# A change to a kernel

A Trainium2 kernel in raw Bass. Each change is traced through the code before it is run; then its result is given, and at the end why.

## The inputs

From the reference program:

~~~python
D_MODEL = 1024
BATCH = 1
SEQ = 256
DEPTH = 1
DEC_BATCH = 1
DEC_SEQ = 1024
PAST_LEN = 128
N_META = 16
D_MIX = D_MODEL
D_POOL = D_MIX // 4
POOL_WINDOWS = (2, 4, 8, 16)
N_POOL_GROUPS = len(POOL_WINDOWS)
D_POOL_GROUP = D_POOL // N_POOL_GROUPS
D_MLSTM = D_MIX - D_POOL
N_HEADS = 4
HEAD_DIM = D_MLSTM // N_HEADS
CHUNK = 64
CONV_K = 3
N_GATE = 4 * N_HEADS
N_IN = D_POOL + 4 * D_MLSTM + N_GATE
N_EXPERTS = 16
CAPACITY_FACTOR = 2
D_FF = D_MODEL
EPS = 1e-6
NEG = -1e30
kernel_name = "hybrid_pool_mlstm_ec_encoder"
_drawn_inputs = setup_inputs
def setup_inputs(seed: int = 0) -> dict:
    key = jax.random.key(seed)
    ks = jax.random.split(key, 20)
    f32 = jnp.float32
    nrm = lambda k, s, sc: jax.random.normal(k, s, f32) * sc
    gate_base = jnp.array([0.0, 0.0, 3.0, 3.0], f32)[None, :, None]
    return {
        "x_prompt": nrm(ks[0], (BATCH, SEQ, D_MODEL), 1.0),
        "x_sample": nrm(ks[1], (DEC_BATCH, DEC_SEQ, D_MODEL), 1.0),
        "meta_tokens": nrm(ks[2], (N_META, D_MODEL), 1.0),
        "norm1_g": 1.0 + nrm(ks[3], (DEPTH, D_MODEL), 0.02),
        "w_in": nrm(ks[4], (DEPTH, D_MODEL, N_IN), D_MODEL ** -0.5),
        "conv_w": nrm(ks[5], (DEPTH, CONV_K, 2 * D_MLSTM), CONV_K ** -0.5),
        "conv_b": nrm(ks[6], (DEPTH, 2 * D_MLSTM), 0.01),
        "gate_b": gate_base + nrm(ks[7], (DEPTH, 4, N_HEADS), 0.3),
        "pool_w": nrm(ks[8], (DEPTH, N_POOL_GROUPS, D_POOL_GROUP, D_POOL_GROUP), D_POOL_GROUP ** -0.5),
        "pool_scale": 1.0 + nrm(ks[9], (DEPTH, D_POOL), 0.02),
        "mh_norm_g": 1.0 + nrm(ks[10], (DEPTH, D_MLSTM), 0.02),
        "w_out": nrm(ks[11], (DEPTH, D_MIX, D_MODEL), D_MIX ** -0.5),
        "norm2_g": 1.0 + nrm(ks[12], (DEPTH, D_MODEL), 0.02),
        "w_router": nrm(ks[13], (DEPTH, D_MODEL, N_EXPERTS), D_MODEL ** -0.5),
        "w_gate": nrm(ks[14], (DEPTH, N_EXPERTS, D_MODEL, D_FF), D_MODEL ** -0.5),
        "w_up": nrm(ks[15], (DEPTH, N_EXPERTS, D_MODEL, D_FF), D_MODEL ** -0.5),
        "w_down": nrm(ks[16], (DEPTH, N_EXPERTS, D_FF, D_MODEL), D_FF ** -0.5),
        "final_g": 1.0 + nrm(ks[17], (D_MODEL,), 0.02),
    }
def setup_inputs(seed=0):
    import zlib
    import numpy as np
    out = dict(_drawn_inputs(seed))
    spreads = {}
    factors = {'norm1_g': 3.059,
     'conv_b': 37.131,
     'pool_scale': 4.212,
     'mh_norm_g': 11.78,
     'norm2_g': 3.659,
     'final_g': 8.214}
    for name, (base, spread) in spreads.items():
        noise = np.random.default_rng([zlib.crc32(name.encode()), seed]).standard_normal(out[name].shape)
        drawn = base * np.exp(spread * noise) if base else spread * noise
        out[name] = __import__('jax').numpy.asarray(drawn.astype(out[name].dtype))
    for name, factor in factors.items():
        out[name] = (out[name] * factor).astype(out[name].dtype)
    return out
~~~

## The kernel

This version passes the check below. Parts that the changes do not touch are left out, as marked.

~~~python
import math
import numpy as np
import concourse.bass as bass
from concourse import mybir
from concourse.alu_op_type import AluOpType as ALU
from contextlib import ExitStack
F32 = mybir.dt.float32
BF16 = mybir.dt.bfloat16
U32 = mybir.dt.uint32
ACT = mybir.ActivationFunctionType
AX = mybir.AxisListType
P = 128
D = 1024
KT = D // P
N_META, PAD = 16, 48
SEQ_P, SEQ_S = 256, 1024
BOUND = PAD + N_META + SEQ_P
T = BOUND + PAD + N_META + SEQ_S
NT = T // P
BT = BOUND // P
REAL = ((PAD, BOUND), (BOUND + PAD, T))
D_POOL, D_ML = 256, 768
HD = 192
PAIR = 2 * HD
VW = HD + 1
NE = 16
CAP_P, CAP_S = 2 * 272 // NE, 2 * 1040 // NE
SLOTS = CAP_P + CAP_S
SB_ROWS = SLOTS - P
EPS = 1e-6
NEG = -1e30
LN_SCALE = math.log(HD ** -0.5)
CHUNKS = ((0, 512), (512, 1024), (1024, T))
BW = 32
# ... lines 35 to 41 stand in the diff
        o[name] = at
        at += n
    o["end"] = at
    return o
def bank_plan():
    keys = []
    for i in range(NT):
        keys += [("x", i, 0), ("x", i, 1)]
    keys += [("par",)]
    for i in range(NT + 1):
        if i < NT:
            keys.append(("g", i))
        if i:
            keys.append(("gt", i - 1))
# ... lines 56 to 69 stand in the diff
        if i == 0:
            keys += [("yT", 0, 0), ("yT", 0, 1)]
        if i < NT:
            keys += [("wo", i, 0), ("wo", i, 1)]
            if i + 1 < NT:
                keys += [("yT", i + 1, 0), ("yT", i + 1, 1)]
        if i:
            keys += [("tT", i - 1, 0), ("tT", i - 1, 1), ("lg", i - 1)]
    keys += [("af", g) for g in range(3)] + [("ix",)]
    plan, used = {}, [0, 0, 0]
    for n, key in enumerate(keys):
        used[n % 3] += 1
        plan[key] = (n % 3, used[n % 3])
# ... lines 83 to 85 left out
        self.eng, self.sem, self.n = eng, sem, 0
    def do(self, ins):
        ins.then_inc(self.sem, 1)
        self.n += 1
        return self.n
    def settle(self):
        self.eng.wait_ge(self.sem, self.n)
def encoder_program(nc, x_prompt, x_sample, meta, g1, w_in, conv_w, conv_b, gate_b, pool_w, pool_scale,
                    mh_g, w_out, g2, w_router, w_gate, w_up, w_down, final_g, rcount, y_prompt, y_sample):
    plan, off = bank_plan(), layout()
# ... lines 96 to 99 left out
    with ctx:
        def sb(name, shape, dt=F32):
            return ctx.enter_context(nc.sbuf_tensor(name, shape, dt))
        def sem(name):
            return ctx.enter_context(nc.semaphore(name))
        arena = sb("arena", [P, off["end"]])
        def area(name, n, parts=P, shift=0):
            a = off[name] + shift if isinstance(name, str) else name + shift
            return arena[0:parts, a:a + n]
# ... lines 109 to 113 left out
        par = sb("par", [P, 56])
        small = sb("small", [P, 96])
# ... lines 116 to 119 left out
        ps = [ctx.enter_context(nc.psum_tensor(f"bank{b}", [P, 512], F32)) for b in range(8)]
        hT = area("hT", KT * T).rearrange("p (k t) -> p k t", k=KT)
        qT = area("qT", 3 * T).rearrange("p (j t) -> p j t", j=3)
        kT = area("kT", 3 * T).rearrange("p (j t) -> p j t", j=3)
        qkT = (qT, kT)
        q1h = area("q1h", T)
        og = area("og", NT * PAIR).rearrange("p (i h d) -> p i h d", i=NT, h=2)
        v = area("v", NT * 2 * VW).rearrange("p (i h d) -> p i h d", i=NT, h=2)
        Cb = area("Cb", NT * 3 * VW).rearrange("p (i j d) -> p i j d", i=NT, j=3)
        Cf = area("Cf", 3 * VW).rearrange("p (j d) -> p j d", j=3)
        Wb = [area("W", KT * PAIR, shift=s * KT * PAIR).rearrange("p (k n) -> p k n", k=KT) for s in range(2)]
        Z = area("Z", 1424)
        negM = area("negM", T, NR)
        E = area("E", 512)
        Pm = area("Pm", 512)
        inter = area("inter", 4 * VW).rearrange("p (q d) -> p q d", q=4)
        num = area("num", 4 * VW).rearrange("p (q d) -> p q d", q=4)
        kw = area("kw", 2 * PAIR).rearrange("p (s h d) -> p s h d", s=2, h=2)
        hh = area("hh", 2 * PAIR).rearrange("p (s h d) -> p s h d", s=2, h=2)
# ... lines 139 to 146 stand in the diff
        prow = area("E", P, 48)
# ... lines 148 to 155 stand in the diff
        wout_in = sem("wout_in")
# ... lines 157 to 163 stand in the diff
        params_in = sem("params_in")
        prow_in, gw_in, gb_in = sem("prow_in"), sem("gw_in"), sem("gb_in")
        pool_par_in, mhg_in = sem("pool_par_in"), sem("mhg_in")
        zeroed = sem("zeroed")
        ident_done = sem("ident_done")
        masks_done = sem("masks_done")
        w_slot_in = [sem("w_slot0_in"), sem("w_slot1_in")]
        act_step, dve_step, pool_step = sem("act_step"), sem("dve_step"), sem("pool_step")
        rows_dve = sem("rows_dve")
        rows_act = sem("rows_act")
        rows_ready = sem("rows_ready")
        mixed_ready = sem("mixed_ready")
        pw_ready = sem("pw_ready")
        ypool_out = sem("ypool_out")
        centre_tap = sem("centre_tap")
# ... lines 179 to 185 stand in the diff
        y_scaled, y_out = sem("y_scaled"), sem("y_out")
        x_rows = {0: [(PAD, meta[:, :]), (64, x_prompt[0, 0:64, :])],
                  1: [(0, x_prompt[0, 64:192, :])],
# ... lines 189 to 197 stand in the diff
            return direction * BW + head
        def multiplied(eng, key):
            b, k = plan[key]
            eng.wait_ge(full[b], k)
        def read_out(eng, key):
            b, k = plan[key]
            eng.wait_ge(free[b], k)
        state_key = [k for p in range(2) for k in
                     [("cb1", p, i) for i in range(NT - 1, 0, -1)] + [("cf1", p, i) for i in range(NT)]]
# ... lines 207 to 213 stand in the diff
            def _(sp):
                w_view = w_in[0].rearrange("(k p) n -> p k n", p=P)
                def load_w(n):
                    c, w = w_blocks[n]
                    if n >= 2:
# ... lines 219 to 234 stand in the diff
                    for n, (what, d) in enumerate(((0, 0), (0, 1), (1, 0), (1, 1))):
                        src = gw[:, :, (2 * what + d) * 4:(2 * what + d) * 4 + 4]
                        c = what * NR + d * BW
                        sp.dma_start(Wg[:, :, c:c + 4], src).then_inc(gw_in, 16)
                        sp.dma_start(gb[d * BW:d * BW + 4, what:what + 1],
# ... lines 240 to 249 stand in the diff
                    sp.dma_start(psc[:, j, :], pool_scale[0:1, j * P:(j + 1) * P].to_broadcast([P, P])).then_inc(pool_par_in, 16)
                sp.dma_start(mhg, mh_g[0:1, 0:PAIR].to_broadcast([P, PAIR])).then_inc(mhg_in, 16)
# ... lines 252 to 262 stand in the diff
                                lo, hi = 4 * g, min(4 * g + 4, NT)
                                sp.dma_start(y_d[lo * P:hi * P, j * P:(j + 1) * P].rearrange("(i p) n -> p i n", p=P),
                                             ypool[:, 0:(hi - lo) * P].rearrange("p (i n) -> p i n", n=P)).then_inc(ypool_out, 16)
                    if n == 6:
                        sp.wait_ge(og_ready, NT)
                        sp.dma_start(mhg, mh_g[0:1, PAIR:D_ML].to_broadcast([P, PAIR])).then_inc(mhg_in, 16)
# ... lines 269 to 275 stand in the diff
                             area("og", NT * PAIR).rearrange("p (i n) -> p i n", i=NT)).then_inc(y_out, 16)
                sp.wait_ge(y_out, 32)
                sp.wait_ge(ypool_out, 96)
            @block.gpsimd
            def _(pool):
                st = Steps(pool, pool_step)
# ... lines 282 to 298 left out
                pool.tensor_tensor(pw[:, :, :], pw[:, :, :], psc[:, :, :], ALU.mult).then_inc(pw_ready, 1)
# ... lines 300 to 318 left out
                for p in range(2):
                    for i in range(NT):
# ... lines 321 to 323 left out
                        pool.tensor_tensor(og[:, i, :, :], og[:, i, :, :],
                                           mhg.rearrange("p (h d) -> p h d", h=2), ALU.mult).then_inc(og_ready, 1)
                    for i in range(NT):
                        pool.wait_ge(hh_ready, p * NT + i + 1)
                        pool.wait_ge(og_ready, p * NT + i + 1)
                        pool.tensor_tensor(og[:, i, :, :], og[:, i, :, :], hh[:, i % 2, :, :], ALU.mult).then_inc(y_raw, 1)
                    pool.wait_ge(rs_ready, p + 1)
                    pool.wait_ge(y_raw, (p + 1) * NT)
                    ogf = area("og", NT * PAIR).rearrange("p (n d) -> p n d", d=HD)
                    pool.tensor_tensor(ogf, ogf, ss_h[:, :].unsqueeze(2).to_broadcast([P, 2 * NT, HD]), ALU.mult).then_inc(y_scaled, 1)
            @block.scalar
            def _(act):
                st = Steps(act, act_step)
                def evac(key, out, src, func=ACT.Copy, **kw_):
                    b, k = plan[key]
# ... lines 339 to 353 stand in the diff
                evac(("par",), par[:, 0:48], lambda b: b[:, 0:48])
                for i in range(NT):
                    evac(("g", i), gtok[:, i, :], lambda b: b[:, 0:2 * NR])
                act.wait_ge(rows_dve, 1)
                st.do(act.activation(R[2], R[1], ACT.Abs))
                st.settle()
                st.do(act.activation(R[2], R[2], ACT.Exp, scale=-1.0))
                st.settle()
                act.activation(R[2], R[2], ACT.Ln, bias=1.0).then_inc(rows_act, 1)
                for j in range(2):
                    if j:
                        act.wait_ge(mixed_ready, 1)
                    for c, (lo, hi) in enumerate(CHUNKS):
                        b, k = plan[("u", j, c)]
                        act.wait_ge(full[b], k)
                        if j == 0 and c == 0:
                            act.wait_ge(zeroed, 3)
                        act.activation(U[:, 8 + lo:8 + hi], ps[b][:, 0:hi - lo], ACT.Copy).then_inc(free[b], 1)
# ... lines 372 to 387 left out
                def conv_centre(p, w, j):
# ... lines 389 to 391 left out
                    if n == 3:
                        b, k = plan[("po", 1, 2)]
                        act.wait_ge(full[b], k)
                    for c, (lo, hi) in enumerate(CHUNKS):
                        b, k = plan[("qk", p, w, j, c)]
                        act.wait_ge(full[b], k)
                        if n == 0 and c == 0:
                            act.wait_ge(zeroed, 4)
                        act.activation(Z[:, 1 + lo:1 + hi], ps[b][:, 0:hi - lo], ACT.Copy).then_inc(free[b], 1)
                    act.wait_ge(free[b], k)
                    ct = w * 6 + p * 3 + j
                    act.activation(qkT[w][:, j, :], Z[:, 1:1 + T], ACT.Identity, scale=par[:, 12 + ct:13 + ct],
                                   bias=par[:, 36 + ct:37 + ct]).then_inc(centre_tap, 1)
                def silu(p, w, j):
                    n = (p * 2 + w) * 3 + j
                    act.wait_ge(taps_done, n + 1)
                    if w == 0 and j == 1:
# ... lines 409 to 412 left out
                        act.memzero(qT[64:P, 1, :]).then_inc(silu_done, 1)
                    else:
                        act.activation(qkT[w][:, j, :], qkT[w][:, j, :], ACT.Silu).then_inc(silu_done, 1)
                def weigh_keys(key, p, i, d, n):
                    b, k = plan[key]
                    act.wait_ge(full[b], k)
# ... lines 419 to 423 left out
                    last.then_inc(free[b], 1)
                def decays(p, i, n):
                    act.wait_ge(full[3], n + 1)
                    if n:
                        read_out(act, ("S", (n - 1) // NT, (n - 1) % NT))
                    for q, (d, h) in enumerate(ORDER):
                        r = row(d, 2 * p + h)
                        last = act.activation(E[:, q * P:(q + 1) * P], ps[3][:, q * P:(q + 1) * P], ACT.Exp,
                                              bias=cols[:, i, 3, r:r + 1])
                    last.then_inc(free[3], 1)
                def square_hh(p, i):
# ... lines 435 to 437 left out
                    for h in range(2):
                        act.wait_ge(hh_sq, 2 * (p * NT + i) + h) if p + i + h else None
                        act.activation(junk_h, hh[:, i % 2, h, :], ACT.Square, accum_out=ss_h[:, 2 * i + h:2 * i + h + 1]).then_inc(hh_sq, 1)
                for p in range(2):
                    for w in range(2):
                        for j in range(3):
                            conv_centre(p, w, j)
# ... lines 445 to 450 stand in the diff
                                act.wait_ge(full[b], k)
                                if n:
                                    act.wait_ge(ypool_out, 16 * n)
                                wd = 512 if n % 3 < 2 else (NT - 8) * P
                                act.activation(ypool[:, 0:wd], ps[b][:, 0:wd], ACT.Copy).then_inc(free[b], 1)
                    if p == 0:
                        for i in range(NT):
                            evac(("rc", i), cols[:, i, :, :], lambda b: b[:, 0:4 * NR].rearrange("p (a n) -> p a n", a=4))
                        evac(("sp",), spc[:, :, :], lambda b: b[:, 0:12 * NT].rearrange("p (a n) -> p a n", a=12))
                        b, k = plan[("sp",)]
                        act.wait_ge(free[b], k)
                    for i in range(NT):
                        b, k = plan[("vo", p, i, 0)]
# ... lines 464 to 473 stand in the diff
                        n += 1
                    decays(p, 0, p * NT)
                    for i in range(NT):
                        weigh_keys(("kf", p, i), p, i, 0, n)
                        n += 1
                        m = p * NT + i
                        for half in range(2):
                            act.wait_ge(full[4 + half], m + 1)
                            if m and half == 0:
                                act.wait_ge(free[7], m)
                            for hd in range(2):
                                q = 2 * half + hd
                                r = row(ORDER[q][0], 2 * p + hd)
                                last = act.activation(inter[:, q, :], ps[4 + half][:, hd * VW:(hd + 1) * VW], ACT.Copy,
                                                      scale=cols[:, i, 0, r:r + 1])
                            last.then_inc(free[4 + half], 1)
                        if i + 1 < NT:
                            decays(p, i + 1, m + 1)
                        if i:
                            square_hh(p, i - 1)
                    square_hh(p, NT - 1)
                    act.wait_ge(ms_ready, p + 1)
                    act.activation(ss_h[:, :], ss_h[:, :], ACT.Sqrt).then_inc(rms_ready, 1)
            @block.vector
# ... lines 498 to 524 stand in the diff
                st.do(dve.memset(R[6][0:4, BOUND:BOUND + 1], 0.0))
                st.do(dve.memset(R[6][BW:NR, T - BOUND:T - BOUND + 1], 0.0))
                for i in range(NT):
                    b, k = plan[("gt", i)]
                    dve.wait_ge(full[b], k)
                    src = ps[b][0:NR, 0:2 * P].rearrange("p (r t) -> p r t", r=2)
                    st.do(dve.tensor_copy(R01[0:BW, :, tile_cols(i)], src[0:BW, :, :]))
                    dve.tensor_copy(R01[BW:NR, :, tile_cols(NT - 1 - i)], src[BW:NR, :, ::-1]).then_inc(free[b], 1)
                dve.wait_ge(free[b], k)
                dve.memset(U[:, 0:8], 0.0)
                dve.memset(U[:, 8 + T:1424], 0.0).then_inc(zeroed, 1)
                dve.memset(Z[:, 0:1], 0.0)
                dve.memset(Z[:, 1 + T:2 + T], 0.0).then_inc(zeroed, 1)
# ... lines 538 to 585 left out
                def outer_taps(p, w, j):
# ... lines 587 to 592 left out
                    dve.scalar_tensor_tensor(o, Z[:, 2:2 + T], par[:, 24 + ct:25 + ct], o, ALU.mult, ALU.add).then_inc(taps_done, 1)
                def update_state(new, old, k0, k1, p, d, i):
                    for j in range(3):
                        b, k = plan[k0 if j < 2 else k1]
                        if j != 1:
                            dve.wait_ge(full[b], k)
# ... lines 599 to 603 left out
                        else:
                            last.then_inc(free[b], 1)
                    dve.wait_ge(free[b], k)
                for p in range(2):
# ... lines 608 to 610 left out
                    if p == 0:
                        b, k = plan[("rc", NT - 1)]
                        dve.wait_ge(full[b], k)
                        dve.memset(v[:, :, :, HD:VW], 1.0).then_inc(ones_set, 1)
                        st.do(dve.memset(Cb[:, NT - 1, :, :], 0.0))
                        b, k = plan[("sp",)]
                        dve.wait_ge(free[b], k)
# ... lines 618 to 621 left out
                    for i in range(NT):
                        m = p * NT + i
                        dve.wait_ge(free[3], m + 1)
                        b, k = plan[("S", p, i)]
                        dve.wait_ge(full[b], k)
                        if m:
                            dve.wait_ge(full[7], m)
                        S = ps[b][:, 0:2 * P].rearrange("p (h t) -> p h t", h=2).unsqueeze(1).to_broadcast([P, 2, 2, P])
                        e4 = E.rearrange("p (d h t) -> p d h t", d=2, h=2)
                        dve.tensor_tensor(Pm.rearrange("p (d h t) -> p d h t", d=2, h=2), S, e4, ALU.mult).then_inc(free[b], 1)
                        update_state(Cf, Cf, ("cf0", p, i), ("cf1", p, i), p, 0, i)
                        for half in range(2):
                            dve.wait_ge(free[4 + half], m + 1)
                            dve.wait_ge(full[6 + half], m + 1)
                            q = slice(2 * half, 2 * half + 2)
                            dve.tensor_tensor(num[:, q, :], ps[6 + half][:, 0:2 * VW].rearrange("p (q d) -> p q d", q=2),
                                              inter[:, q, :], ALU.add).then_inc(free[6 + half], 1)
                        dve.wait_ge(free[7], m + 1)
                        den = num[:, :, HD]
                        st.do(dve.scalar_tensor_tensor(small[:, 0:4], den, -1.0, den, ALU.mult, ALU.max))
                        st.settle()
                        for half, d in ((0, 1), (1, 0)):
                            r = row(d, 2 * p)
                            st.do(dve.tensor_tensor(small[:, 4 + 2 * half:6 + 2 * half], small[:, 2 * half:2 * half + 2], cols[:, i, 2, r:r + 2], ALU.max))
                        st.settle()
                        st.do(dve.reciprocal(small[:, 8:12], small[:, 4:8]))
                        if m >= 2:
                            dve.wait_ge(hh_sq, 2 * (m - 1))
                            dve.wait_ge(y_raw, m - 1)
                        st.settle()
                        for h in range(2):
                            st.do(dve.tensor_scalar(hh[:, i % 2, h, :], num[:, h, 0:HD], small[:, 8 + h:9 + h], None, ALU.mult))
                        st.settle()
                        for h in range(2):
                            st.do(dve.scalar_tensor_tensor(hh[:, i % 2, h, :], num[:, 2 + h, 0:HD], small[:, 10 + h:11 + h],
                                                           hh[:, i % 2, h, :], ALU.mult, ALU.add))
# ... lines 658 to 660 left out
                    dve.tensor_scalar(ss_h[:, :], ss_h[:, :], 1.0 / HD, EPS, ALU.mult, ALU.add).then_inc(ms_ready, 1)
# ... lines 662 to 664 left out
            def _(pe):
                def bank(key):
                    b, k = plan[key]
                    if k > 1:
                        pe.wait_ge(free[b], k - 1)
                    return b
                pe.wait_ge(ident_done, 1)
                for i in range(NT):
                    pe.wait_ge(xn_done, i + 1)
                    for h in range(2):
                        b = bank(("x", i, h))
                        for k in range(4):
                            c = (4 * h + k) * P
                            last = pe.transpose(ps[b][:, k * P:(k + 1) * P], xn[i % 2][:, c:c + P], ident[:, :])
                        last.then_inc(full[b], 1)
                pe.wait_ge(prow_in, 32)
# ... lines 681 to 688 stand in the diff
                        for k in range(KT):
                            last = pe.matmul(ps[b][:, 0:2 * NR], hT[:, k, tile_cols(i)], Wg[:, k, :], start=k == 0, stop=k == KT - 1)
                        last.then_inc(full[b], 1)
                    if i:
                        bg, kg = plan[("g", i - 1)]
                        pe.wait_ge(free[bg], kg)
                        b = bank(("gt", i - 1))
                        for r in range(2):
                            last = pe.transpose(ps[b][0:NR, r * P:(r + 1) * P], gtok[:, i - 1, r * NR:(r + 1) * NR], ident[:, :])
                        last.then_inc(full[b], 1)
                pe.wait_ge(w_slot_in[0], 16)
                for j in range(2):
                    for c, (lo, hi) in enumerate(CHUNKS):
# ... lines 702 to 704 left out
                        last.then_inc(full[b], 1)
                def state_products(k0, k1, p, i, n, d):
# ... lines 707 to 712 left out
                    pe.matmul(ps[b0][64:P, VW:2 * VW], kwf[:, HD:2 * P], v[:, i, 1, :], start=True, stop=True).then_inc(full[b0], 1)
                    b1 = bank(k1)
                    pe.matmul(ps[b1][:, 0:VW], kwf[:, 2 * P:3 * P], v[:, i, 1, :], start=True, stop=True).then_inc(full[b1], 1)
                def decay_exponents(p, i, n):
                    if n:
                        pe.wait_ge(free[3], n)
                    pe.matmul(ps[3][:, :], ident_b[:, :], masks[:, 1 if i == BT else 0, :, :].unsqueeze(2).to_broadcast([P, 2, 2, P]),
                              start=True, stop=False)
                    for q, (d, h) in enumerate(ORDER):
                        r = row(d, 2 * p + h)
                        last = pe.matmul(ps[3][:, q * P:(q + 1) * P], ident[0:NR, r:r + 1].to_broadcast([NR, P]),
                                         negM[0:NR, tile_cols(i)], start=False, stop=q == 3)
                    last.then_inc(full[3], 1)
                def queries(h, i):
                    c = tile_cols(i)
                    return ((qT[:, 0, c], 0), (qT[:, 1, c], 1)) if h == 0 else ((q1h[:, c], 1), (qT[:, 2, c], 2))
                def transpose_keys(key, i):
                    b = bank(key)
# ... lines 731 to 740 stand in the diff
                                b = bank(("qk", p, w, j, c))
                                for k in range(KT):
# ... lines 743 to 748 stand in the diff
                                pe.wait_ge(mixed_ready, j + 1)
                                src = mix0 if j == 0 else PA[:, 8:8 + T]
                                for g in range(3):
                                    b = bank(("po", j, g))
                                    for a in range(4 * g, min(4 * g + 4, NT)):
                                        c = (a - 4 * g) * P
                                        last = pe.matmul(ps[b][:, c:c + P], src[:, tile_cols(a)], pw[:, j, :], start=True, stop=True)
                                    last.then_inc(full[b], 1)
                    if p == 0:
                        pe.wait_ge(rows_ready, 1)
                        for i in range(NT):
                            b = bank(("rc", i))
                            for n, rr in enumerate((R[1], R[2], R[3], R[5])):
                                last = pe.transpose(ps[b][:, n * NR:(n + 1) * NR], rr[:, tile_cols(i)], ident[0:NR, 0:NR])
                            last.then_inc(full[b], 1)
                        b = bank(("sp",))
                        for pp in range(2):
                            for d in range(2):
                                for j in range(3):
                                    a = ((pp * 2 + d) * 3 + j) * NT
                                    for h in ((0,), (0, 1), (1,))[j]:
                                        parts = slice(0, P) if j != 1 else slice(64 * h, 64 * h + 64)
                                        n = P if j != 1 else 64
                                        r = row(d, 2 * pp + h)
# ... lines 773 to 792 stand in the diff
                    for i in range(NT):
                        m = p * NT + i
                        b = bank(("S", p, i))
                        for h in range(2):
                            for a, (q, j) in enumerate(queries(h, i)):
                                last = pe.matmul(ps[b][:, h * P:(h + 1) * P], kT[:, j, tile_cols(i)], q,
                                                 start=a == 0, stop=a == 1)
                        last.then_inc(full[b], 1)
                        transpose_keys(("kf", p, i), i)
                        for half, d in ((0, 1), (1, 0)):
                            if m:
                                pe.wait_ge(free[4 + half], m)
                            read_out(pe, ("cf1", p, i - 1) if d == 0 and i else ("cb1", p, 1))
# ... lines 806 to 810 left out
                            last.then_inc(full[4 + half], 1)
# ... lines 812 to 816 left out
                        for half in range(2):
                            if m:
                                pe.wait_ge(free[6 + half], m)
# ... lines 820 to 823 left out
                            last.then_inc(full[6 + half], 1)
# ... lines 825 to 852 left out
        with nc.Block() as block:
            @block.sync
            def _(sp):
                sp.dma_start(g2b, g2[0:1, :].to_broadcast([P, D])).then_inc(g2_in, 16)
                sp.dma_start(wr, w_router[0].rearrange("(k p) e -> p k e", p=P)).then_inc(wr_in, 16)
                def load(i):
# ... lines 859 to 865 left out
                    for p0, src in x_rows[i]:
                        sp.dma_start(x_t[i % 2][p0:p0 + src.shape[0], :], src).then_inc(x3_in[i % 2], 16)
# ... lines 868 to 883 left out
            def _(act):
# ... lines 885 to 887 left out
                def move(key, out):
                    multiplied(act, key)
                    act.activation(out, ps[plan[key][0]][:, :], ACT.Copy).then_inc(free[plan[key][0]], 1)
# ... lines 891 to 896 left out
                for i in range(NT + 1):
                    if i < NT:
# ... lines 899 to 907 left out
                        act.activation(small[:, 32 + i:33 + i], small[:, 16 + i:17 + i], ACT.Sqrt).then_inc(x2_sq, 1)
                    if i:
# ... lines 910 to 913 left out
                        act.activation(L[:, i - 1, :], ps[b][:, 0:NE], ACT.Copy).then_inc(free[b], 1)
                act.wait_ge(soft_dve, 1)
                act.activation(L, L, ACT.Exp).then_inc(soft_act, 1)
                for g in range(3):
# ... lines 918 to 920 left out
                    act.activation(AF[:, 512 * g:512 * g + w], ps[b][0:NE, 0:w], ACT.Copy).then_inc(free[b], 1)
            @block.vector
            def _(dve):
                st = Steps(dve, topk_step)
                dve.memset(x_t[0][0:64, :], 0.0).then_inc(x3_clear, 1)
                for i in range(NT):
# ... lines 927 to 935 left out
                    for h in range(2):
# ... lines 937 to 939 left out
                        dve.tensor_tensor(x2[i % 2][:, c], ps[b][:, :], x_t[i % 2][:, c], ALU.add).then_inc(free[b], 1)
# ... lines 941 to 947 left out
                    dve.scalar_tensor_tensor(t_t[i % 2], x2[i % 2], small[:, 48 + i:49 + i], g2b, ALU.mult, ALU.mult).then_inc(t_ready, 1)
# ... lines 949 to 957 left out
                dve.tensor_tensor(L, L, smx[:, :].unsqueeze(2).to_broadcast([P, NT, NE]), ALU.mult).then_inc(aff_ready, 1)
# ... lines 959 to 984 left out
            def _(pe):
                def bank(key):
                    b, k = plan[key]
                    if k > 1:
                        pe.wait_ge(free[b], k - 1)
                    return b
                def transposes(name, i, src):
                    for h in range(2):
# ... lines 993 to 996 left out
                        last.then_inc(full[b], 1)
# ... lines 998 to 1000 left out
                for i in range(NT + 1):
                    if i < NT:
                        for h in range(2):
# ... lines 1004 to 1009 left out
                            last.then_inc(full[b], 1)
# ... lines 1011 to 1013 left out
                    if i:
# ... lines 1015 to 1022 left out
                        last.then_inc(full[b], 1)
                pe.wait_ge(aff_ready, 1)
                for g in range(3):
# ... lines 1026 to 1028 left out
                    last.then_inc(full[b], 1)
# ... lines 1030 to 1035 left out
                last.then_inc(full[b], 1)
# ... lines 1037 to 1053 left out
        with nc.Block() as block:
# ... lines 1055 to 1098 left out
            def _(act):
# ... lines 1100 to 1104 left out
                def results(e):
                    for dp in range(4):
                        act.wait_ge(dn_full, e * 4 + dp + 1)
                        act.activation(yeT[:, 2 * dp:2 * dp + 2, :], pair_of_tiles(4 + dp % 2), ACT.Copy).then_inc(dn_done, 1)
# ... lines 1109 to 1115 left out
            def _(dve):
# ... lines 1117 to 1120 left out
                def hidden(e, fp):
                    dve.wait_ge(sil_done, e * 4 + fp + 1)
                    dve.tensor_tensor(hidT[:, 2 * fp:2 * fp + 2, :], pair_of_tiles(2 + fp % 2), sil[:, fp % 2, :, :], ALU.mult).then_inc(hid_done, 1)
                def scaled(e, m):
# ... lines 1125 to 1128 left out
                    dve.tensor_scalar(yeS[0:n, blk, 512 * h:512 * h + 512], ps[7][0:n, :], gatec[0:n, blk, bass.ds(e, 1)], None,
                                      ALU.mult).then_inc(o_done, 1)
# ... lines 1131 to 1216 left out
        with nc.Block() as block:
            @block.sync
            def _(sp):
                sp.dma_start(fgb, final_g.rearrange("(a n) -> a n", a=1).to_broadcast([P, D])).then_inc(fg_in, 16)
                for i in range(NT):
                    sp.dma_start(fin[i], acc_d[i * P:(i + 1) * P, :]).then_inc(fin_in[i], 16)
                for i in range(NT):
                    sp.wait_ge(fin_ready, i + 1)
                    for p0, dst in outs[i]:
                        sp.dma_start(dst, fin[i][p0:p0 + dst.shape[0], :]).then_inc(y_stored, 16)
                sp.wait_ge(y_stored, 16 * NT)
            @block.scalar
            def _(act):
                st = Steps(act, sem("act_step_d"))
                for i in range(NT):
# ... lines 1232 to 1238 left out
                    act.activation(small[:, 32 + i:33 + i], small[:, 16 + i:17 + i], ACT.Sqrt).then_inc(fin_sq, 1)
            @block.vector
            def _(dve):
                st = Steps(dve, sem("dve_step_d"))
                dve.wait_ge(fg_in, 16)
                for i in range(NT):
# ... lines 1245 to 1247 left out
                    dve.scalar_tensor_tensor(fin[i], fin[i], small[:, 48 + i:49 + i], fgb, ALU.mult, ALU.mult).then_inc(fin_ready, 1)
# ... lines 1249 to 1270 left out
~~~

## The check

Each version is built for the chip and then run in the instruction-level simulator with its race detector on. The run must end, and the outputs must be finite and agree with the reference within bounds. A version can fail by a data race, a semaphore race, a deadlock, NaN or inf, wrong values, a read of memory that it has not written, or a refusal by the build. The simulator fills memory that was never written with NaN and refuses most reads of bytes that still belong to an earlier tile. The race detector takes semaphore waits and drains, with what follows from them, as order. Queue order serves between TensorE's matmuls and transposes, except in the row-tile case below; on another engine it does not order a compute instruction's write after an earlier compute instruction's read, whatever the distance. It also counts as data races, when nothing orders them, two engines on one PSUM bank and 32-partition quadrant, reads included; two matmuls from different row tiles of one tiling mode into one bank and quadrant; and two Pool instructions in which different Q7 cores both read or both write the same 16 partitions, the cores being counted from each operand's start partition. A wait on an engine's compute instruction covers its earlier compute instructions. Most reads of SBUF or PSUM bytes last written under another tensor's name are refused, padding included.

## Change 1, to the kernel above

~~~diff
--- before.py
+++ after.py
@@ -35,7 +35,7 @@
 NR = BW + 4
 def layout():
     o, at = {}, 0
-    for name, n in (("hT", KT * T), ("qT", 3 * T), ("kT", 3 * T), ("og", NT * PAIR), ("v", NT * 2 * VW + 2),
+    for name, n in (("hT", KT * T), ("qT", 3 * T), ("kT", 3 * 1424), ("og", NT * PAIR), ("v", NT * 2 * VW + 2),
                     ("Cb", NT * 3 * VW + 1), ("W", 2 * KT * PAIR), ("Z", 1424), ("negM", T), ("E", 512),
                     ("Pm", 512), ("inter", 4 * VW), ("num", 4 * VW), ("kw", 2 * PAIR), ("Cf", 3 * VW + 1),
                     ("hh", 2 * PAIR), ("mhg", PAIR), ("q1h", T), ("pw", 2 * P), ("junk", HD)):
@@ -56,14 +56,17 @@
     keys += [("u", j, c) for j in range(2) for c in range(3)]
     for p in range(2):
         keys += [("qk", p, 0, j, c) for j in range(3) for c in range(3)]
+        keys += [("vo", p, i, 1) for i in range(NT)]
         if p == 0:
             keys += [("po", j, g) for j in range(2) for g in range(3)]
         keys += [("qk", p, 1, j, c) for j in range(3) for c in range(3)]
         if p == 0:
             keys += [("rc", i) for i in range(NT)] + [("sp",)]
-        keys += [("vo", p, i, w) for w in range(2) for i in range(NT)]
+        keys += [("vo", p, i, 0) for i in range(NT)]
+        keys += [("kb", p, NT - 1)]
         for i in range(NT - 1, 0, -1):
-            keys += [("kb", p, i), ("cb0", p, i), ("cb1", p, i)]
+            keys += [("kb", p, i - 1)] if i > 1 else []
+            keys += [("cb0", p, i), ("cb1", p, i)]
         for i in range(NT):
             keys += [("S", p, i), ("kf", p, i), ("cf0", p, i), ("cf1", p, i)]
     for i in range(NT + 1):
@@ -139,8 +142,8 @@
         mhg = area("mhg", PAIR)
         Wg = area("kw", KT * 2 * NR).rearrange("p (k n) -> p k n", k=KT)
         pw = area("pw", 2 * P).rearrange("p (j n) -> p j n", j=2)
-        psc = area("num", 2 * P).rearrange("p (j n) -> p j n", j=2)
-        xin = [area("qT", D, shift=s * D) for s in range(2)]
+        psc = area("Cf", 2 * P).rearrange("p (j n) -> p j n", j=2)
+        xin = [area("og", D, shift=i * D) for i in range(4)] + [area("v", D, shift=i * D) for i in range(NT - 4)]
         xn = [area("qT", D, shift=(2 + s) * D) for s in range(2)]
         g1b = area("kT", D)
         gtok = area("Z", NT * 2 * NR).rearrange("p (i n) -> p i n", i=NT)
@@ -148,8 +151,8 @@
         R = [area("v", T, NR, shift=n * T) for n in range(7)]
         R01 = area("v", 2 * T, NR).rearrange("p (r t) -> p r t", r=2)
         U, PA, PB = (area("kT", 1424, shift=n * 1424) for n in range(3))
-        rc_t = area("kT", T, shift=3 * 1424)
-        mix0 = area("kT", T, shift=3 * 1424 + T)
+        rc_t = area("E", T)
+        mix0 = area("E", T, shift=T)
         ypool = area("hh", 512)
         junk_h = area("junk", HD)
         wout = area(0, KT * D).rearrange("p (k n) -> p k n", k=KT)
@@ -157,7 +160,7 @@
         junk_b = area(47 * D, D)
         full = [sem(f"bank{b}_full") for b in range(8)]
         free = [sem(f"bank{b}_free") for b in range(8)]
-        x_in = [sem("x_in0"), sem("x_in1")]
+        x_in = [sem(f"x_in{i}") for i in range(NT)]
         x_clear = sem("x_clear")
         sq_done = sem("sq_done")
         xn_done = sem("xn_done")
@@ -179,7 +182,7 @@
         taps_done = sem("taps_done")
         silu_done = sem("silu_done")
         og_ready = sem("og_ready")
-        ones_set = sem("ones_set")
+        ones_set, eps_set, pw_zeroed = sem("ones_set"), sem("eps_set"), sem("pw_zeroed")
         hh_ready, hh_sq = sem("hh_ready"), sem("hh_sq")
         y_raw = sem("y_raw")
         ms_ready, rms_ready, rs_ready = sem("ms_ready"), sem("rms_ready"), sem("rs_ready")
@@ -189,9 +192,7 @@
                   2: [(0, x_prompt[0, 192:256, :]), (112, meta[:, :])]}
         for i in range(3, NT):
             x_rows[i] = [(0, x_sample[0, (i - 3) * P:(i - 2) * P, :])]
-        def x_count(i):
-            return 16 * sum(len(x_rows[n]) for n in range(i % 2, i + 1, 2))
-        w_blocks = [(0, D_POOL)] + [(D_POOL + w * D_ML + p * PAIR, PAIR) for p in range(2) for w in range(4)]
+        w_blocks = [(0, D_POOL)] + [(D_POOL + w * D_ML + p * PAIR, PAIR) for p in range(2) for w in (0, 3, 1, 2)]
         def tile_cols(i):
             return slice(i * P, (i + 1) * P)
         def row(direction, head):
@@ -207,7 +208,7 @@
         kw_key = [k for p in range(2) for k in
                   [("kb", p, i) for i in range(NT - 1, 0, -1)] + [("kf", p, i) for i in range(NT)]]
         block_last = [("u", 1, 2)] + [k for p in range(2) for k in
-                                      (("qk", p, 0, 2, 2), ("qk", p, 1, 2, 2), ("vo", p, NT - 1, 0), ("vo", p, NT - 1, 1))]
+                                      (("qk", p, 0, 2, 2), ("vo", p, NT - 1, 1), ("qk", p, 1, 2, 2), ("vo", p, NT - 1, 0))]
         ORDER = [(1, 0), (1, 1), (0, 0), (0, 1)]
         with nc.Block() as block:
             @block.sync
@@ -219,16 +220,15 @@
                         multiplied(sp, block_last[n - 2])
                     sp.dma_start(Wb[n % 2][:, :, 0:w], w_view[:, :, c:c + w]).then_inc(w_slot_in[n % 2], 16)
                 def load_x(i):
-                    if i in (0, BT):
-                        sp.wait_ge(x_clear, 1 if i == 0 else 2)
-                    if i >= 2:
-                        sp.wait_ge(xn_done, i - 1)
-                        sp.wait_ge(sq_done, i - 1)
+                    if i == 0:
+                        sp.wait_ge(x_clear, 2)
                     for p0, src in x_rows[i]:
-                        sp.dma_start(xin[i % 2][p0:p0 + src.shape[0], :], src).then_inc(x_in[i % 2], 16)
+                        sp.dma_start(xin[i][p0:p0 + src.shape[0], :], src).then_inc(x_in[i], 16)
                 load_x(1)
                 load_x(0)
+                load_x(2)
                 sp.dma_start(g1b, g1[0:1, :].to_broadcast([P, D])).then_inc(params_in, 16)
+                load_x(3)
                 sp.wait_ge(zeroed, 2)
                 gw = w_in[0][:, 3328:3344].rearrange("(k p) n -> p k n", p=P)
                 with nc.allow_non_contiguous_dma(reason="gate columns"):
@@ -240,10 +240,11 @@
                                      gate_b[0, 2 * what + d:2 * what + d + 1, :].rearrange("a h -> h a")).then_inc(gb_in, 16)
                 sp.dma_start(prow[0:36, :], conv_w[0].rearrange("k (c p) -> (k c) p", p=P)).then_inc(prow_in, 16)
                 sp.dma_start(prow[36:48, :], conv_b[0].rearrange("(c p) -> c p", p=P)).then_inc(prow_in, 16)
+                for i in range(4, NT):
+                    load_x(i)
                 load_w(0)
-                for i in range(2, NT):
-                    load_x(i)
                 load_w(1)
+                sp.wait_ge(pw_zeroed, 1)
                 for j in range(2):
                     for g in range(2):
                         sp.dma_start(pw[64 * g:64 * g + 64, j, 64 * g:64 * g + 64], pool_w[0, 2 * j + g, :, :]).then_inc(pool_par_in, 16)
@@ -252,11 +253,13 @@
                 for j in range(2):
                     if j:
                         sp.wait_ge(mixed_ready, 1)
+                    else:
+                        read_out(sp, ("par",))
                     for g in range(2):
                         sp.dma_start(rc_t[64 * g:64 * g + 64, :], rcount[2 * j + g:2 * j + g + 1, :].to_broadcast([64, T])).then_inc(params_in, 16)
                 for n in range(2, len(w_blocks)):
                     load_w(n)
-                    if n == 3:
+                    if n == 4:
                         for j in range(2):
                             for g in range(3):
                                 read_out(sp, ("po", j, g))
@@ -269,7 +272,7 @@
                         sp.wait_ge(y_scaled, 1)
                         sp.dma_start(y_d[:, D_POOL:D_POOL + PAIR].rearrange("(i p) n -> p i n", p=P),
                                      area("og", NT * PAIR).rearrange("p (i n) -> p i n", i=NT)).then_inc(y_out, 16)
-                multiplied(sp, ("vo", 1, NT - 1, 1))
+                multiplied(sp, ("vo", 1, NT - 1, 0))
                 sp.dma_start(wout, w_out[0].rearrange("(k p) n -> p k n", p=P)).then_inc(wout_in, 16)
                 sp.wait_ge(y_scaled, 2)
                 sp.dma_start(y_d[:, D_POOL + PAIR:D].rearrange("(i p) n -> p i n", p=P),
@@ -339,15 +342,14 @@
                     act.wait_ge(full[b], k)
                     return act.activation(out, src(ps[b]), func, **kw_).then_inc(free[b], 1)
                 def move_xT(i):
-                    for h in range(2):
-                        evac(("x", i, h), hT[:, 4 * h:4 * h + 4, tile_cols(i)], lambda b: b[:, :].rearrange("p (k t) -> p k t", k=4))
+                    evac(("x", i, 0), hT[:, 0:4, tile_cols(i)], lambda b: b[:, :].rearrange("p (k t) -> p k t", k=4))
                 for i in range(NT):
-                    act.wait_ge(x_in[i % 2], x_count(i))
-                    st.do(act.activation(area("Pm", D), xin[i % 2], ACT.Square, accum_out=small[:, i:i + 1]))
-                    st.settle()
-                    st.do(act.activation(small[:, 16 + i:17 + i], small[:, i:i + 1], ACT.Copy, scale=1.0 / D, bias=EPS))
-                    st.settle()
-                    act.activation(small[:, 32 + i:33 + i], small[:, 16 + i:17 + i], ACT.Sqrt).then_inc(sq_done, 1)
+                    act.wait_ge(x_in[i], 16 * len(x_rows[i]))
+                    st.do(act.activation(area("Pm", D), xin[i], ACT.Square, accum_out=small[:, i:i + 1]))
+                    if i == 0:
+                        act.wait_ge(eps_set, 1)
+                    st.settle()
+                    act.activation(small[:, 32 + i:33 + i], small[:, i:i + 1], ACT.Sqrt, scale=1.0 / D, bias=small[:, 94:95]).then_inc(sq_done, 1)
                     if i:
                         move_xT(i - 1)
                 move_xT(NT - 1)
@@ -445,6 +447,11 @@
                             silu(p, w, j)
                             if p == 0 and w == 0 and j == 0:
                                 gate_rows()
+                        if w == 0:
+                            if p == 1:
+                                act.wait_ge(y_out, 16)
+                            for i in range(NT):
+                                evac(("vo", p, i, 1), og[:, i, :, :], lambda b: b[:, 0:PAIR].rearrange("p (h d) -> p h d", h=2), ACT.Sigmoid)
                         if p == 0 and w == 0:
                             for n in range(6):
                                 b, k = plan[("po", n // 3, n % 3)]
@@ -464,10 +471,6 @@
                         if i == 0:
                             act.wait_ge(ones_set, 1)
                         evac(("vo", p, i, 0), v[:, i, :, 0:HD], lambda b: b[:, 0:PAIR].rearrange("p (h d) -> p h d", h=2))
-                    if p == 1:
-                        act.wait_ge(y_out, 16)
-                    for i in range(NT):
-                        evac(("vo", p, i, 1), og[:, i, :, :], lambda b: b[:, 0:PAIR].rearrange("p (h d) -> p h d", h=2), ACT.Sigmoid)
                     n = p * (2 * NT - 1)
                     for i in range(NT - 1, 0, -1):
                         weigh_keys(("kb", p, i), p, i, 1, n)
@@ -498,27 +501,31 @@
             def _(dve):
                 st = Steps(dve, dve_step)
                 dve.memset(xin[0][0:64, :], 0.0).then_inc(x_clear, 1)
+                dve.memset(xin[BT][64:P, :], 0.0).then_inc(x_clear, 1)
+                dve.memset(small[:, 94:95], EPS).then_inc(eps_set, 1)
                 dve.memset(Wg[:, :, :], 0.0).then_inc(zeroed, 1)
                 dve.memset(gb[:, :], 0.0).then_inc(zeroed, 1)
                 st.do(dve.memset(q1h[0:64, :], 0.0))
-                st.do(dve.memset(pw[:, :, :], 0.0))
+                dve.memset(pw[:, :, :], 0.0).then_inc(pw_zeroed, 1)
                 st.do(dve.memset(small[:, 95:96], LN_SCALE))
                 dve.wait_ge(ident_done, 1)
                 st.do(dve.tensor_copy(ident_b[:, :], ident[:, :]))
+                def move_xT(i):
+                    multiplied(dve, ("x", i, 1))
+                    b = plan[("x", i, 1)][0]
+                    dve.tensor_copy(hT[:, 4:8, tile_cols(i)], ps[b][:, :].rearrange("p (k t) -> p k t", k=4)).then_inc(free[b], 1)
                 for i in range(NT):
-                    if i == BT:
-                        dve.wait_ge(xn_done, 1)
-                        dve.wait_ge(sq_done, 1)
-                        dve.memset(xin[0][64:P, :], 0.0).then_inc(x_clear, 1)
                     dve.wait_ge(sq_done, i + 1)
                     st.do(dve.reciprocal(small[:, 48 + i:49 + i], small[:, 32 + i:33 + i]))
                     if i == 0:
                         dve.wait_ge(params_in, 16)
                     if i >= 2:
-                        b, k = plan[("x", i - 2, 1)]
-                        dve.wait_ge(full[b], k)
-                    st.settle()
-                    dve.scalar_tensor_tensor(xn[i % 2], xin[i % 2], small[:, 48 + i:49 + i], g1b, ALU.mult, ALU.mult).then_inc(xn_done, 1)
+                        multiplied(dve, ("x", i - 2, 1))
+                    st.settle()
+                    dve.scalar_tensor_tensor(xn[i % 2], xin[i], small[:, 48 + i:49 + i], g1b, ALU.mult, ALU.mult).then_inc(xn_done, 1)
+                    if i:
+                        move_xT(i - 1)
+                move_xT(NT - 1)
                 st.do(dve.memset(R[6], 1.0))
                 st.settle()
                 st.do(dve.memset(R[6][:, 0:T:P], 0.0))
@@ -681,8 +688,8 @@
                 b = bank(("par",))
                 pe.transpose(ps[b][:, 0:48], prow[0:48, :], ident[0:48, 0:48]).then_inc(full[b], 1)
                 pe.wait_ge(gw_in, 64)
-                b, k = plan[("x", NT - 1, 1)]
-                pe.wait_ge(free[b], k)
+                for h in range(2):
+                    read_out(pe, ("x", NT - 1, h))
                 for i in range(NT + 1):
                     if i < NT:
                         b = bank(("g", i))
@@ -731,10 +738,17 @@
                     for j in range(3):
                         last = pe.transpose(ps[b][:, j * P:(j + 1) * P], kT[:, j, tile_cols(i)], ident[:, :])
                     last.then_inc(full[b], 1)
+                def tokens_by_block(p, w, nb):
+                    pe.wait_ge(w_slot_in[nb % 2], 16 * (nb // 2 + 1))
+                    for i in range(NT):
+                        b = bank(("vo", p, i, w))
+                        for k in range(KT):
+                            last = pe.matmul(ps[b][:, 0:PAIR], hT[:, k, tile_cols(i)], Wb[nb % 2][:, k, :], start=k == 0, stop=k == KT - 1)
+                        last.then_inc(full[b], 1)
                 pe.wait_ge(masks_done, 1)
                 for p in range(2):
                     for w in range(2):
-                        nb = 1 + 4 * p + w
+                        nb = 1 + 4 * p + 2 * w
                         pe.wait_ge(w_slot_in[nb % 2], 16 * (nb // 2 + 1))
                         for j in range(3):
                             for c, (lo, hi) in enumerate(CHUNKS):
@@ -743,6 +757,8 @@
                                     last = pe.matmul(ps[b][:, 0:hi - lo], Wb[nb % 2][:, k, j * P:(j + 1) * P], hT[:, k, lo:hi],
                                                      start=k == 0, stop=k == KT - 1)
                                 last.then_inc(full[b], 1)
+                        if w == 0:
+                            tokens_by_block(p, 1, 2 + 4 * p)
                         if p == 0 and w == 0:
                             pe.wait_ge(pw_ready, 1)
                             for j in range(2):
@@ -773,20 +789,15 @@
                                         last = pe.matmul(ps[b][parts, a:a + NT], ident[0:NR, r:r + 1].to_broadcast([NR, n]),
                                                          S1[:, :], start=True, stop=True)
                         last.then_inc(full[b], 1)
-                    for w in range(2):
-                        nb = 3 + 4 * p + w
-                        pe.wait_ge(w_slot_in[nb % 2], 16 * (nb // 2 + 1))
-                        for i in range(NT):
-                            b = bank(("vo", p, i, w))
-                            for k in range(KT):
-                                last = pe.matmul(ps[b][:, 0:PAIR], hT[:, k, tile_cols(i)], Wb[nb % 2][:, k, :], start=k == 0, stop=k == KT - 1)
-                            last.then_inc(full[b], 1)
+                    tokens_by_block(p, 0, 4 + 4 * p)
                     n = p * (2 * NT - 1)
                     pe.wait_ge(silu_done, 6 * (p + 1))
                     b, k = plan[("vo", p, NT - 1, 0)]
                     pe.wait_ge(free[b], k)
+                    transpose_keys(("kb", p, NT - 1), NT - 1)
                     for i in range(NT - 1, 0, -1):
-                        transpose_keys(("kb", p, i), i)
+                        if i > 1:
+                            transpose_keys(("kb", p, i - 1), i - 1)
                         state_products(("cb0", p, i), ("cb1", p, i), p, i, n, 1)
                         n += 1
                     decay_exponents(p, 0, p * NT)
~~~

### Trace

1. Hunks in order.
 - Layout: `kT` grows from 3*1408 to 3*1424 words.
 - `bank_plan`: `vo` w=1 moves after `qk` w=0; each `kb` goes one step ahead of its `cb0`/`cb1`.
 - Areas: `psc` to `Cf`; `xin` becomes 11 tiles over `og` and `v`; `rc_t`, `mix0` move to `E` onward.
 - Semaphores: `x_in` per tile, plus `eps_set` and `pw_zeroed`.
 - `w_blocks` order (0, 3, 1, 2); `block_last` follows.
 - SP: loads without slot waits, `pw_zeroed`, `read_out(sp, ("par",))`, ypool store at n == 4, `wout` key.
 - ACT: moves only half 0 of x; Sqrt takes scale and bias; sigmoid of `og` moves earlier.
 - DVE: two clears, an EPS memset, and the move of half 1.
 - PE: waits for both halves, `tokens_by_block`, early key transposes.

2. Sizes. T = 1408, NT = 11, BT = 2. `U, PA, PB` take 4272 words, exactly the new `kT`, so they no longer reach `og`. `xin` 0..3 end at word 4096 of `og` (4224). The other seven end at word 7168 from `v`; `v` plus `Cb` is 4248 + 6370 = 10618. From `E`, the offsets are Pm 512, inter 1024, num 1796, kw 2568, Cf 3336. So `rc_t` is 0..1408 and `mix0` 1408..2816, reaching 248 words into kw; `psc` is 3336..3592, inside `Cf`. The arena grows 192 bytes to 50502 words, 202008 bytes. Some tensors sit in omitted lines, so the full total cannot be formed; nothing printed reaches the limit.

3. Are the x tiles initialised and ordered? DVE clears `xin[0][0:64]` and `xin[BT][64:P]`, and SP waits `x_clear` 2 before loading tile 0, then tile 2. Tile 0 then gets rows 48–63 and 64–127; tile 2 gets 0–63 and 112–127 with zeros between. ACT waits 32 for tiles 0 and 2, 16 for the rest. DVE reads `xin[i]` after `sq_done` i+1, which covers ACT's wait. All rows have a writer.

4. Does the Sqrt bias exist in time? DVE memsets `small[:, 94:95]`, increments `eps_set`, and ACT waits it at i = 0. `st.settle()` also precedes the Sqrt, which covers the accumulator output. sqrt(sum/D + EPS) is the old value. The square's junk in `Pm` is settled each trip.

5. Splitting the evacuation: do ACT and DVE share a bank? Key (x,i,h) is number 2i+h, bank (2i+h) mod 3, so halves of one tile differ.
 - i = 0: banks 0 and 1; i = 1: banks 2 and 0. PE's use of bank 0 for (x,1,1) waits `free` 1, from ACT's move of (x,0,0).
 - i = 5: numbers 10, 11 wait for numbers 7 (DVE) and 8 (ACT).
 - i = 10: 20, 21 wait for 17 and 18.
 Each `free[b]` step is serialised by PE's next wait, whichever engine increments it, so no increment can stand in for another. For deadlock: DVE at trip i does xn(i), then the move of i-1, which PE can produce because ACT's trip i-1 has freed (x,i-2,0). ACT's square of tile i never needs xn(i). The gates wait `read_out(pe, ("x", NT - 1, h))` for both h, covering all of hT.

6. Does reusing `v` and `og` race with x reads? R01 is written at v 0..2816 by DVE, which itself read xin there. Queue order would not cover that write after read, but DVE waits `full` for ("gt", i); PE got there after `xn_done` 11, which covers the xn reads and, through `sq_done`, ACT's. R[6] starts at v+8448, past xin. ACT's sigmoid into `og` waits a later PE product, so the same chain orders it.

7. `rc_t` over `prow` and the squares' junk: the load waits for the `par` evacuation. ACT does that after every square, and PE has read `prow`. `params_in` also carries g1b: could an rc load satisfy DVE's wait of 16? The par transpose follows all x transposes, hence `xn_done`, hence that wait has passed. `mix0` covers 248 words of Wg; its exact writer is in omitted lines, but its input U comes from ACT after the `u` products, which follow the gate products on PE. Later writers of E, Pm, inter, num and kw all wait on PE products issued after `po`, which read mix0 and waited `mixed_ready`.

8. `psc` in `Cf`: is it overwritten while Pool reads it? The printed updates of Cf follow DVE's wait on `rc`, which PE issues after `pw_ready`. The Cf clear is in omitted lines and shows no fault here. The pw DMAs now lack the slot waits that once delayed them, but `pw_zeroed` closes the memset-before-DMA order.

9. Weight slots. Blocks are 1 q, 2 o, 3 k, 4 v, and 5–8 likewise. PE takes 1, 2, 3, 4 with `nb` = 1+4p+2w and 2+4p, 4+4p. Block 4 waits slot 0 at 48 (loads 0, 2, 4); block 7 waits slot 1 at 64; block 8 waits 80. Load n waits `block_last[n - 2]`: entries u, qk0, vo1, qk1, vo0 match. `wout` over hT waits vo(1,10,0), now the last reader of hT.

10. Waits around the early `og`. Could n == 4 deadlock? Load 4 waits vo(0,10,1), which PE issues before `po`; block 3 is already loaded; ACT drains og, then po, and SP stores each ypool. At n == 6 SP waits `og_ready` 11 and `y_scaled` 1. PE for p = 0 needs only blocks 1–4, so that pass finishes. For p = 1 ACT waits `y_out` 16 before writing og; SP stores og once Pool scaled it. Blocks 5 and 6 are loaded before that wait, 7 and 8 after. No cycle appears. Pool's wait for og is in omitted lines.

11. Key transposes. Let kb10 be number a. Then kb9 is a+1, cb0_10 a+2, cb1_10 a+3, kb8 a+4, cb0_9 a+5, cb1_9 a+6. cb1_10 needs kb10 weighed; kb8 needs kb9 weighed, into the other kw slot; kb7 (a+7) needs kb8 weighed into kb10's kw slot, already released by cb1_10. The last trip, i = 1, adds no transpose, and PE's loop makes the same choice as the plan. The wait on free of vo(p,10,0) still precedes all state products.

12. The riskiest new access is `rc_t`/`mix0` over prow, junk and Wg; `read_out(sp, ("par",))` together with PE order closes it. Counts, banks and slots agree throughout; only omitted mixing, Cf and Pool lines leave doubt. The forecast is a pass.

Verdict before the run: it passes the check (chance of passing: 86 in 100).

### Result

The version failed with a data race.

~~~text
RaceCondition: Single-core race (core 0)
WRITE(arena) without proper synchronization with prior op READ(arena) that updates ypool_out to 96, but this WRITE only waited on ypool_out >= 80. The prior op is SDMA packets on HWDGE queue of SP (qSPDynamicHW) engines 0,1,2,3,4,5,6,7,8,9,10,11,12,13,14,15 (#45 on engine 0).
Prior Instruction I-111 :  SP DMACopy wait:S[bank1_free]>=26 out=[dt.float32@mixer_out_set+1048704:[[1024, 128], [131072, 3], [1, 128]]] in=[dt.float32@arena_set+47494:[[50502, 128], [128, 3], [1, 128]]] queue=qSPDynamicHW mode=Copy oob_is_err=True cce_op=AluOpType.bypass single_packet=False ant_dge_precooked=True  update:S[ypool_out]+=16
Current Instruction I-1561 : DVE TensorScalarPtr wait:S[dve_step]>=85 out=[dt.float32@arena_set+47494:[[50502, 128], [1, 192]]] in=[dt.float32@arena_set+45374:[[50502, 128], [1, 192]], dt.float32@small_set+8:[[96, 128], [1, 1]]] op0=AluOpType.mult reverse0=False op1=AluOpType.bypass reverse1=False apply_transpose=False is_tensor_scalar_addr=False is_scalar_tensor_tensor=False is_tensor_tensor_scan=False negate_second_output=False  update:S[dve_step]++1
~~~

## Trying a fix

The message's read is the sixth `ypool` store: row 1024, column 128 of `y_d`, so j = 1, g = 2, raising `ypool_out` to 96. The write is DVE's first product into `hh[:, 0, 0, :]`; both start at 47494, because `ypool` is `area("hh", 512)`. ACT's waits before evacuations 1 to 5 stop at 80, and SP waits for 96 only at its end. Formerly the stores preceded load 4; its writes followed their reads within each ring, and PE waited for that load before the products leading to `hh`. `if n == 4:` puts them behind load 4; load 5 serves only p = 1. DVE therefore needs a wait for 96 before its first `hh` write. Placing it there keeps the new load order. The other printed arena store, `og`, already has its `y_out` waits.

~~~diff
--- before.py
+++ after.py
@@ -653,4 +653,6 @@
                         st.settle()
                         st.do(dve.reciprocal(small[:, 8:12], small[:, 4:8]))
+                        if m == 0:
+                            dve.wait_ge(ypool_out, 96)
                         if m >= 2:
                             dve.wait_ge(hh_sq, 2 * (m - 1))
~~~

Six stores of 16 make 96, and nothing else printed raises `ypool_out`, so the wait covers every read of `ypool` before any `hh` write, both slots included. SP issues the stores after load 4 and the `po` evacuations, none of which needs `hh`, so no cycle arises. No space is added. What remains is a second fault in the p = 1 pass, with its early `og` writes and left-out Pool waits; the printed order there looks closed. Chance of passing: 86 in 100.

The patched version passed the check.

The pass confirms that the wait at `m == 0` orders the reported pair; the patched version was not run on a chip. It cures the fault, keeps `if n == 4:`, and gives up only overlap between unfinished pool stores and the first `hh` write. "The other printed arena store" miscounts: `og` is stored twice, guarded by `act.wait_ge(y_out, 16)` and `sp.wait_ge(y_out, 32)`. The run showed no second fault in the p = 1 pass, whose left-out Pool waits cannot be judged from the print.

## Why change 1 failed

Within one ring a later packet's write comes after an earlier packet's read, so a wait on load 4 used to prove the store's reads done. A load issued before the stores proves nothing about them. On a chip nothing orders the pair either: the Trainium skill's page "DMA: Bandwidth & Descriptors" makes the full completion count the sign that a DMA is done, and no wait before the write asked for 96. Stored pool rows could be corrupted if the write came before the store's read.

The trace in hindsight. Step 10 stopped short: what it says of deadlock holds, but it took up the move to n == 4 only as a deadlock question and left the stores at "SP stores each ypool", with no check of who later overwrites their source. Step 7's list of the later writers of "E, Pm, inter, num and kw" serves `rc_t` and `mix0`, but no step made such a list for `hh`, which `ypool` aliases.

Step 9 counted load 4 at 48 correctly but did not compare its place with the stores before and after the change. The printed lines sufficed to raise the question: DVE's waits just before the `hh` write name `hh_sq` and `y_raw` only for `m >= 2`.

Step 12 named `rc_t`/`mix0` as the riskiest access; the message blames neither. Its claim that "only omitted mixing, Cf and Pool lines leave doubt" was false too: both accesses of the racing pair stand in printed lines. The patched version needed no change to the bank, slot and size counts of steps 2, 5, 9 and 11.

To carry over. When a change moves DMA stores past a later load on the same HWDGE queue, check whether a wait on that load was what proved the stores' reads finished, and find, before the next compute instruction that writes the stores' source area, a wait that still proves it: on the stores' full completion count, or on a later DMA whose writes follow the stores' reads on every ring that the stores use.
